# A change to a kernel

A Trainium2 kernel in Tile. Each change is traced through the code before it is run; then its result is given, and at the end why.

## The inputs

From the reference program:

~~~python
D_MODEL = 2048
BATCH = 1
SEQ = 256
DEPTH = 1
DEC_BATCH = 8
DEC_SEQ = 4
PAST_LEN = 2048
PAGE_SIZE = 128
CONV_DIM = D_MODEL // 2
CONV_GROUPS = 8
CONV_WIDTH = 3
SG_DIM = D_MODEL // 2
SG_GROUPS = 8
SG_HEAD = SG_DIM // SG_GROUPS
CHUNK = 128
D_FF = -(-8 * D_MODEL // (3 * 256)) * 256
N_MOD = 6
EPS = 1e-6
IN_SPLITS = (CONV_DIM, CONV_DIM, CONV_DIM, SG_DIM, SG_DIM, D_MODEL, D_MODEL)
IN_COLS = sum(IN_SPLITS)
kernel_name = "hybrid_shortconv_gmlp_decoder_step"
_drawn_inputs = setup_inputs
def setup_inputs(seed: int = 0) -> dict:
    key = jax.random.key(seed)
    ks = jax.random.split(key, 24)
    nrm = lambda k, shape, scale: jax.random.normal(k, shape, jnp.float32) * scale
    L = DEPTH
    return {
        "x_prompt": nrm(ks[0], (BATCH, SEQ, D_MODEL), 1.0),
        "x_sample": nrm(ks[1], (DEC_BATCH, DEC_SEQ, D_MODEL), 1.0),
        "state_conv": nrm(ks[2], (L, DEC_BATCH, CONV_WIDTH - 1, CONV_DIM), 1.0),
        "c_prompt": nrm(ks[3], (BATCH, D_MODEL), 1.0),
        "c_sample": nrm(ks[4], (DEC_BATCH, D_MODEL), 1.0),
        "g_mix": 1.0 + nrm(ks[5], (L, D_MODEL), 0.02),
        "g_ffn": 1.0 + nrm(ks[6], (L, D_MODEL), 0.02),
        "w_ada": nrm(ks[7], (L, D_MODEL, N_MOD * D_MODEL), 0.5 * D_MODEL ** -0.5),
        "b_ada": nrm(ks[8], (L, N_MOD * D_MODEL), 0.02),
        "w_in": nrm(ks[9], (L, D_MODEL, IN_COLS), D_MODEL ** -0.5),
        "w_conv": nrm(ks[10], (L, CONV_WIDTH, CONV_DIM), CONV_WIDTH ** -0.5),
        "g_v": 1.0 + nrm(ks[11], (L, SG_DIM), 0.02),
        "w_sg": nrm(ks[12], (L, SG_GROUPS, CHUNK, CHUNK), CHUNK ** -0.5),
        "b_sg": 1.0 + nrm(ks[13], (L, SG_GROUPS, CHUNK), 0.02),
        "w_pa": nrm(ks[14], (L, CONV_DIM, D_MODEL), CONV_DIM ** -0.5),
        "w_pb": nrm(ks[15], (L, SG_DIM, D_MODEL), SG_DIM ** -0.5),
        "w_out": nrm(ks[16], (L, D_MODEL, D_MODEL), D_MODEL ** -0.5),
        "w_ffn_in": nrm(ks[17], (L, D_MODEL, 2 * D_FF), D_MODEL ** -0.5),
        "w_ffn_out": nrm(ks[18], (L, D_FF, D_MODEL), D_FF ** -0.5),
        "g_final": 1.0 + nrm(ks[19], (D_MODEL,), 0.02),
    }
def setup_inputs(seed=0):
    import zlib
    import numpy as np
    out = dict(_drawn_inputs(seed))
    spreads = {}
    factors = {'g_ffn': 8.0, 'g_v': 7.889, 'b_sg': 24.519, 'g_final': 8.369}
    for name, (base, spread) in spreads.items():
        noise = np.random.default_rng([zlib.crc32(name.encode()), seed]).standard_normal(out[name].shape)
        drawn = base * np.exp(spread * noise) if base else spread * noise
        out[name] = __import__('jax').numpy.asarray(drawn.astype(out[name].dtype))
    for name, factor in factors.items():
        out[name] = (out[name] * factor).astype(out[name].dtype)
    return out
~~~

## The kernel

This version passes the check below. Parts that the changes do not touch are left out, as marked.

~~~python
import contextlib
import functools
import numpy as np
import concourse.bass as bass
from concourse import mybir
F32 = mybir.dt.float32
F32R = mybir.dt.float32r
BF16 = mybir.dt.bfloat16
ALU = mybir.AluOpType
AF = mybir.ActivationFunctionType
P = 128
D = 2048
T = 288
TP = 256
TU = T + 10
NB = 8
NS = 4
NC = 9
DFF = 5632
SLOTS = 92
RAW = 7
LEAD = 12
LAG = 2
SEG = 4
SPB = 4
GK = 0.7978845608028654
GC = 0.044715
EPS = 1e-6
C_BADA, C_GMIX, C_SELK, C_SEL1, C1_END = np.cumsum([0, 96, 16, 18, 9]).tolist()
C_GFFN, C_GFIN, C_WCONV, C_STATE, C_MASK, C_MASKS, C_ID, C2_END = np.cumsum([0, 16, 16, 24, 128, 128, 32, 128]).tolist()
ADA_UNITS = [
    ("a0", (16, 16, 16, 16), 2, 8),
    ("a1", (17, 17, 17, 17), 2, 8),
    ("aC", (18, 18, 2, 2), 3, 2),
    ("aD", (21, 21, 5, 5), 3, 2),
    ("aE", (24, 28, 8, 12), 4, 1),
    ("a2", (32, 36, 40, 44), 4, 1),
    ("a3", (48, 52, 56, 60), 4, 1),
    ("a4", (64, 68, 72, 76), 4, 1),
    ("a5", (80, 84, 88, 92), 4, 1),
]
TB = (0, 128, 160)
SINGLE = 10
FIRST = 16
ROOTLESS = 48
LATER = 48
ON_VECTOR = (2, 5, 7, 9, 10, 12, 14, 18, 19, 22, 23, 26, 27, 30, 32, 35, 37, 41, 43, 45, 47)
XCUT = (0, 1, 2, 6, 10, 14, 16)
STREAMS = {
    "w0": (0, 1, FIRST),
    "wK": (1, 1, FIRST - SINGLE),
    "wA": (0, 2, 8),
    "wB": (2, 3, 4),
    "wX": (5, 3, 4),
    "wS": (1, 7, 2),
    "wC": (2, 6, 2),
    "wD": (8, 8, 2),
    "pa": (0, 8, 2),
    "pb": (0, 8, 2),
# ... lines 60 to 67 left out
def decoder_kernel(tc, d):
    nc = tc.nc
    from contextlib import ExitStack
    with ExitStack() as es:
        def pool(name, bufs=1, **kw):
            return es.enter_context(tc.tile_pool(name=name, bufs=bufs, **kw))
        pc = pool("const")
        pw = pool("wstream")
        pslot = pool("slots", SLOTS)
        ptmp = pool("tmp", 5)
        pps = pool("psum", 4, space=bass.MemoryType.PSUM)
        with tc.manual_schedule(engines={nc.tensor.engine}):
            _body(tc, nc, d, pc, pw, pslot, ptmp, pps)
def _body(tc, nc, d, pc, pw, pslot, ptmp, pps):
    ids = [0]
    def nm(s):
        ids[0] += 1
        return f"{s}_{ids[0]}"
    def const(name, shape, dt=F32):
        return pc.tile(shape, dt, tag=name, name=name)
    def slot(dt=F32, shape=(P, T)):
        return pslot.tile(list(shape), dt, tag="s", name=nm("s"), padded_shape=[P, TU])
    def tmp(n=T):
        return ptmp.tile([P, n], F32, tag="t", name=nm("t"), padded_shape=[P, TU])
    def psmain():
        return pps.tile([P, 512], F32, tag="main", name=nm("pm"), bufs=4)
    def psmisc():
        return pps.tile([P, 512], F32, tag="misc", name=nm("px"), bufs=3)
    V, A, G, PE, SY = nc.vector, nc.scalar, nc.gpsimd, nc.tensor, nc.sync
    ct = const("ct", [P, 16, NC])
    A.dma_start(ct, d["c"])
    cp1 = const("cp1", [P, C1_END])
    A.dma_start(cp1, d["cpack1"])
    cp = const("cp", [P, C2_END])
    bada = cp1[:, C_BADA : C_BADA + 96]
    gmix = cp1[:, C_GMIX : C_GMIX + 16]
    gffn = cp[:, C_GFFN : C_GFFN + 16]
    gfin = cp[:, C_GFIN : C_GFIN + 16]
    wconv = cp[:, C_WCONV : C_WCONV + 24].rearrange("p (m k) -> p m k", k=3)
    state = cp[:, C_STATE : C_STATE + 128].rearrange("p (m b k) -> p m b k", m=8, k=2)
    ident = cp[:, C_ID : C_ID + 128]
    mask = cp[:, C_MASK : C_MASK + 128]
    masks = cp[:, C_MASKS : C_MASKS + 32]
    selk = cp1[:, C_SELK : C_SELK + 18]
    sel1 = cp1[:, C_SEL1 : C_SEL1 + 9]
    x = const("x", [P, 16, T])
    def load_x(i):
        a, b = XCUT[i : i + 2]
        SY.dma_start(x[:, a:b, :], d["x"][:, a:b, :])
    ones = const("ones", [P, P])
    V.memset(ones, 1.0)
    mhalf = const("mhalf", [P, 16])
    V.memset(mhalf, -0.5)
    cs = const("cs", [P, 16, 32])
    V.memset(cs, 0.0)
    ctt = const("ctt", [P, 16, NC])
    A.activation(ctt, ct, AF.Tanh, scale=0.5)
    V.scalar_tensor_tensor(ctt, ctt, 1.0, ct, ALU.add, ALU.mult)
    cs_made = V.tensor_scalar(cs[:, :, :NC], ctt, 0.5, None, ALU.mult)
    mod = const("mod", [P, 96, NC])
    gm1 = const("gm1", [P, 16, NC])
    gm2 = const("gm2", [P, 16, NC])
    zout = const("zout", [P, 8, 18])
    end = const("end", [P, 2, TU - TP])
    G.memset(end, 0.0)
    bada1 = const("bada1", [P, 2])
    class SquareSum:
        def __init__(self):
            self.acc, self.last = None, None
        def add(self, a, cuts=((0, T),)):
            q = tmp() if self.last is not None else ptmp.tile([P, T], F32, tag="acc", name=nm("acc"), bufs=1)
            for o, e in cuts:
                A.activation(q[:, o:e], a[:, o:e], AF.Square)
            if self.last is not None:
                if self.acc is None:
                    self.acc = self.last
                else:
                    V.tensor_tensor(self.acc, self.acc, self.last, ALU.add)
            self.last = q
    def token_rstd(ss, n, half=False, gaps=None):
        got = {}
        V.tensor_tensor(ss.acc, ss.acc, ss.last, ALU.add)
        def fold():
            got["ps"] = psmisc()
            square_sum(got["ps"], ss.acc, True, True)
        steps = [fold, lambda: roots(got, n, half)]
        for f, gap in zip(steps, gaps or (0, 0, 0)):
            if gaps:
                later(f, gap)
            else:
                f()
        return got
    def sums(got, ss, first):
        if first:
            got["ps"] = psmisc()
        square_sum(got["ps"], ss.acc if first else ss.last, first, not first)
    def square_sum(ps, a, first, last):
        for tb, o in enumerate(TB):
            PE.matmul(
                ps[:, tb : tb + 1],
                a[:, o : o + 128],
                ones[:, 0:1],
                start=first and tb == 0,
                stop=last,
                skip_group_check=True,
            )
    def roots(got, n, half):
        ps = got["ps"]
        r = got["r"] = ptmp.tile([P, 3], F32, tag="r", name=nm("r"), bufs=2)
        e = ptmp.tile([P, 3], F32, tag="e", name=nm("e"), bufs=2)
        V.tensor_scalar(e, ps[:, 0:3], 1.0 / n, EPS, ALU.mult, ALU.add)
        G.tensor_tensor(r, e, mhalf[:, 0:3], ALU.pow)
        if half:
            V.tensor_scalar(r, r, 0.5, None, ALU.mult)
    def rstd_bcast(got):
        r, ps = got["r"], psmisc()
        for tb, o in enumerate(TB):
            PE.transpose(ps[:, o : o + P], r[:, tb : tb + 1].to_broadcast([P, P]), ident)
        return ps[:, :T]
    def triple(out, w, a, first, last, turn=False):
        (wh, wl), (ah, al) = w, a
        PE.matmul(out, wh, ah, start=first, stop=False)
        if turn:
            PE.matmul(out, wl, ah, start=False, stop=False)
        end_ = PE.matmul(out, wh, al, start=False, stop=turn and last)
        if not turn:
            end_ = PE.matmul(out, wl, ah, start=False, stop=last)
        counted()
        return end_
    def counted():
        since[0] += 1
        if S.get("paced") is not None:
            S["used"] += 1
            feed()
    lows = []
    def feed(force=False):
        while lows and (force or S["used"] >= lows[0][0]):
            lows.pop(0)[1]()
        while S["feed"] and S["given"] - S["used"] <= S["feed"][0].lead:
# ... lines 207 to 210 left out
            if b.lead > 5:
                lows.append((S["used"] + LAG, low[0]))
            else:
                low[0]()
            S["given"] += len(b.parts) - n
            if len(b.parts) == b.nk * b.nm:
                S["feed"].pop(0)
    def evicted(b, j):
        if S.get("paced") is None:
            return
        f = S["paced"].pop((b.name, b.idx, j), None)
        if f:
            f()
        elif jobs:
            jobs.pop(0)()
    jobs = []
    pending, since = [], [0]
    def later(f, gap=0):
        if not pending:
            since[0] = 0
        pending.append((f, gap))
    def drain(force=False):
        while pending and (force or since[0] >= pending[0][1]):
            since[0] = 0
            pending.pop(0)[0]()
    def behind(a, b):
        tc.add_manual_dep(
            a.ins,
            b.ins.name,
            mybir.DependencyInfo(mybir.DependencyClass.NoSync, mybir.DependencyReason.DATA),
            reason="program order",
        )
    def sam(ap):
        return ap.rearrange("p (b s) -> p b s", s=NS)
    def bc4(ap):
        return ap.unsqueeze(2).to_broadcast([P, NB, NS])
    def split(a, n=T):
        hi = slot(F32R, (P, n))
        A.copy(hi, a)
        lo = slot(F32R, (P, n))
        V.tensor_tensor(lo, a, hi.bitcast(F32), ALU.subtract)
        return hi, lo
    def normed(kt, rb):
        t = slot()
        V.tensor_tensor(t, x[:, kt, :], rb, ALU.mult)
        return t
    def modulate(ks, get, gm, sh0, out):
        hs, his = {}, {}
        def affine(k, t):
            h = tmp()
            hi = slot(F32R)
            A.activation(
                h[:, :TP], t[:, :TP], AF.Identity, bias=mod[:, sh0 + k, 0:1], scale=gm[:, k, 0:1]
            )
            V.tensor_tensor(sam(h[:, TP:]), sam(t[:, TP:]), bc4(gm[:, k, 1:]), ALU.mult)
            V.tensor_tensor(sam(h[:, TP:]), sam(h[:, TP:]), bc4(mod[:, sh0 + k, 1:]), ALU.add)
            A.copy(hi, h)
            hs[k], his[k] = h, hi
        def finish_(k):
            lo = slot(F32R)
            V.tensor_tensor(lo, hs[k], his[k].bitcast(F32), ALU.subtract)
            out[k] = (his[k], lo)
# ... lines 273 to 281 left out
    def residual(m, ps, gt0, prompt_first=False):
        t = tmp()
        def prompt():
            V.scalar_tensor_tensor(
                x[:, m, :TP], ps[:, :TP], mod[:, gt0 + m, 0:1], x[:, m, :TP], ALU.mult, ALU.add
            )
        if prompt_first:
            prompt()
        V.tensor_tensor(sam(t[:, TP:]), sam(ps[:, TP:T]), bc4(mod[:, gt0 + m, 1:]), ALU.mult)
        if not prompt_first:
            prompt()
        V.tensor_tensor(x[:, m, TP:], t[:, TP:], x[:, m, TP:], ALU.add)
    def gelu2(a):
        q = tmp()
        A.activation(q, a, AF.Square)
        V.tensor_scalar(q, q, GC, 1.0, ALU.mult, ALU.add)
        V.tensor_tensor(q, q, a, ALU.mult)
        A.activation(q, q, AF.Tanh, scale=GK)
        V.scalar_tensor_tensor(a, q, 1.0, a, ALU.add, ALU.mult)
    class Step:
        defer = False
        raw = None
        parts = None
    class Ada(Step):
        cur = {}
        def __init__(self, unit, blk):
            self.name, self.fb, self.nq, self.nk = unit
            self.blk = blk
        def load(self):
            self.ks = 1 if self.fb[0] != self.fb[1] else 2 if self.fb[0] != self.fb[2] else 4
            n = self.nk * 512 * self.nq // self.ks
            self.raw = pw.tile([P, n], F32, tag="raw", name=nm("raw"), bufs=RAW, padded_shape=[P, 2048])
            w = 1024 if self.ks == 4 else n
            for o in range(0, n, w):
                SY.dma_start(self.raw[:, o : o + w], d[self.name][self.blk][:, o : o + w])
        def split(self):
            pass
        half = None
        def run(self):
            w, ks = self.nq * 128, self.ks
            if self.blk == 0:
                Ada.cur[self.name] = pps.tile([P, 512], F32, tag="ada", name=nm("ada"), bufs=1)
            acc = Ada.cur[self.name]
            for k in range(self.nk // ks):
                if self.half and 2 * k * ks == self.nk:
                    self.half()
                for j in range(4):
                    kt = self.blk * self.nk + k * ks + j % ks
                    o = (k * 4 + j) * w
                    PE.matmul(
                        acc[32 * j : 32 * j + 32, :w],
                        cs[:, kt, :],
# ... lines 334 to 336 left out
                        tile_position=(0, 32 * j),
                        skip_group_check=True,
                    )
            if (self.blk + 1) * self.nk == 16 and not self.defer:
                self.tail()
        def copied(self):
            w = self.nq * 128
            ev = ptmp.tile([P, 512], F32, tag="ev", name=nm("ev"), bufs=1)
            A.copy(ev[:, :w], Ada.cur[self.name][:, :w])
            return ev
        def tail(self, gap=3):
            ks, acc = self.ks, Ada.cur[self.name]
            if ks == 1:
                return later(lambda: self.turned(acc), gap)
            ev = self.copied()
            def rest():
                ps = psmisc()
                ng, c = 2, 2 * NC
                for q in range(self.nq):
                    PE.matmul(ps[:, c * q : c * q + c], ev[:, 128 * q : 128 * q + 128], selk, start=True, stop=True)
                pv = ps[:, : c * self.nq].rearrange("p (q j i) -> p q j i", j=ng, i=NC)
                for j in range(ng):
                    f, nq = self.fb[j * ks], self.nq
                    V.tensor_tensor(
                        mod[:, f : f + nq, :],
                        pv[:, :, j, :],
                        bada[:, f : f + nq].unsqueeze(2).to_broadcast([P, nq, NC]),
                        ALU.add,
                    )
            later(rest, gap)
        def turned(self, acc):
            ev = ptmp.tile([P, 512], F32, tag="ev", name=nm("ev"), bufs=1)
            V.transpose(ev, acc)
            tv = ev.rearrange("p (b i) -> p b i", i=32)[:, :, :NC]
            runs = [(self.fb[0], 16)] if self.fb[3] == self.fb[0] + 12 else [(self.fb[0], 8), (self.fb[2], 8)]
            o = 0
            for f, n in runs:
                V.tensor_tensor(
                    mod[:, f : f + n, :],
                    tv[:, o : o + n],
                    bada[:, f : f + n].unsqueeze(2).to_broadcast([P, n, NC]),
                    ALU.add,
                )
                o += n
    class Blk(Step):
        def __init__(self, name, idx, rhs, sink):
            self.name, self.idx, self.rhs, self.sink = name, idx, rhs, sink
            self.k0, self.nk, self.nm = STREAMS[name]
        def load(self, a0=0, a1=None):
            n = self.nk * self.nm * 128
            self.raw = self.raw or pw.tile([P, n], F32, tag="raw", name=nm("raw"), bufs=RAW, padded_shape=[P, 2048])
            for a in range(a0, a1 or n, self.cut or n):
                e = min(n, a + (self.cut or n))
                SY.dma_start(self.raw[:, a:e], d[self.name][self.idx][:, a:e])
        cut, width, outer, lead = None, T, False, LEAD
        def split(self, most=99, low=None):
            n = self.nk * self.nm
# ... lines 394 to 396 left out
            for s in range(len(self.parts), n, per):
# ... lines 398 to 402 left out
                hi = pw.tile([P, w], F32R, tag="hi", name=nm("hi"), bufs=SPB, padded_shape=[P, SEG * 128])
                A.copy(hi, self.raw[:, s * 128 : e * 128])
                lo = pw.tile([P, w], F32R, tag="lo", name=nm("lo"), bufs=SPB, padded_shape=[P, SEG * 128])
                sub = functools.partial(
                    V.tensor_tensor, lo, self.raw[:, s * 128 : e * 128], hi.bitcast(F32), ALU.subtract
                )
                if low is None:
                    sub()
                else:
                    low.append(sub)
                for i in range(e - s):
                    self.parts.append((hi[:, i * 128 : i * 128 + 128], lo[:, i * 128 : i * 128 + 128]))
        def run(self):
            if self.outer:
                return self.run_outer()
            for j in range(self.nm):
# ... lines 419 to 428 left out
        def run_outer(self):
            pss = [psmain() for _ in range(self.nm)]
            h = self.nk // 2
            for k0 in (0, h):
                for j, ps in enumerate(pss):
                    for k in range(k0, k0 + h):
                        triple(ps[:, :T], self.parts[j * self.nk + k], self.rhs(self.k0 + k), k == 0, k == self.nk - 1)
            for j, ps in enumerate(pss):
                self.sink(self.idx * self.nm + j, ps)
            drain()
    class OneTile(Blk):
        held = {}
        def run(self):
            a, turn, hooks = self.rhs(self.k0), [], self.hooks
            (ah, al) = a
            for j in range(self.nm):
                if (self.name, j) == ("w0", 0):
                    pss = [psmain() for _ in range(4)]
                    for i, ps in enumerate(pss):
                        PE.matmul(ps[:, :TU], self.parts[i][0], ah, start=True, stop=False)
                    for i, ps in enumerate(pss):
                        PE.matmul(ps[:, :TU], self.parts[i][1], ah, start=False, stop=False)
                if self.name == "wK":
                    ps = OneTile.held.pop(j)
                    triple(ps[:, :TU], self.parts[j], a, False, True, True)
                elif j < 4:
                    ps = pss[j]
                    PE.matmul(ps[:, :TU], self.parts[j][0], al, start=False, stop=True)
                    counted()
                else:
                    ps = psmisc() if SINGLE <= j < FIRST - 4 or j < 6 else psmain()
                    triple(ps[:, :TU], self.parts[j], a, True, j < SINGLE, True)
                if self.name == "wK" or j < SINGLE:
                    self.sink(j, ps)
                    evicted(self, j)
                else:
                    OneTile.held[j - SINGLE] = ps
                drain()
# ... lines 467 to 469 left out
    class KBlk(Blk):
        def run(self):
            if self.idx == 0:
                S["kps"] = [psmain() if j else psmisc() for j in range(self.nm)]
            nb = 16 // self.nk
            for k in range(self.nk):
# ... lines 476 to 482 left out
            if self.idx == nb - 1:
                drain(True)
                for j, ps in enumerate(S.pop("kps")):
                    self.sink(j, ps)
    class Do(Step):
        def __init__(self, f, gap=0):
            self.f, self.gap = f, gap
        def load(self):
            pass
        split = load
        def run(self):
            self.f()
    units = {u[0]: u for u in ADA_UNITS}
    def ada(name):
        u = units[name]
        return [Ada(u, b) for b in range(16 // u[3])]
    S = {}
    wb = const("wb", [P, 288], BF16)
    G.memset(wb, 1.0)
    idle = psmain()
    def warm(n, out=None):
        out = idle if out is None else out
        for _ in range(n):
            PE.matmul(out[:, :T], wb[:, :P], wb, start=True, stop=True)
    def squares1():
        qa, qb = (pw.tile([P, 2048], F32, tag="raw", name=nm("q"), bufs=RAW) for _ in range(2))
        for q in (qa, qb):
            G.memset(q[:, 7 * T : 7 * T + 1], 0.0)
        def part_of(q, o, n):
            return q[:, o * T : (o + n) * T].rearrange("p (k t) -> p k t", t=T)
        q1, q0, q2, q4 = part_of(qa, 0, 4), part_of(qa, 4, 2), part_of(qb, 0, 4), part_of(qb, 4, 2)
        def square(q, a, b):
            return lambda: A.activation(q, x[:, a:b, :], AF.Square)
        def add(o, q):
            return lambda: V.tensor_tensor(o, o, q, ALU.add)
        S["sq"] = q1[:, 0]
        return {
# ... lines 520 to 531 left out
    def sums1():
        got = S["r1"] = {"ps": psmisc()}
        square_sum(got["ps"], S.pop("sq"), True, True)
        roots(got, D, False)
    def norm1():
        ps = rstd_bcast(S["r1"])
        S["rb1"] = ptmp.tile([P, T], F32, tag="rb", name=nm("rb"), bufs=1)
        A.copy(S["rb1"], ps)
        make_h1(0, 2)
    made = {}
    def pre_h1(k0, k1):
        def scaled(k):
            def f():
                made[k] = normed(k, S["rb1"])
            return f
        return Do(lambda: jobs.extend(scaled(k) for k in range(k0, k1)), None)
    def make_h1(k0, k1):
        def scaled(k):
            made[k] = normed(k, S["rb1"])
        def affine(k):
            t, h = made[k], tmp()
            A.activation(h[:, :TP], t[:, :TP], AF.Identity, bias=mod[:, k, 0:1], scale=gm1[:, k, 0:1])
            V.tensor_tensor(sam(h[:, TP:]), sam(t[:, TP:]), bc4(gm1[:, k, 1:]), ALU.mult)
            V.tensor_tensor(sam(h[:, TP:]), sam(h[:, TP:]), bc4(mod[:, k, 1:]), ALU.add)
            made[k] = h
        def high(k):
            hi = slot(F32R)
            A.copy(hi, made[k])
            made[k] = (made[k], hi)
        def low(k):
            h, hi = made.pop(k)
            lo = slot(F32R)
            V.tensor_tensor(lo, h, hi.bitcast(F32), ALU.subtract)
            h1[k] = (hi, lo)
        def job(i):
            def f():
                for at, part in enumerate(parts):
                    if k0 <= i - at < k1:
                        part(i - at)
            return f
        parts = (affine, high, low) if k0 in made or jobs else (scaled, affine, high, low)
        jobs.extend(job(i) for i in range(k0, k1 + len(parts) - 1))
    def do_jobs():
        while jobs:
            jobs.pop(0)()
    h1, xe = {}, {}
    def scaled_tile(k, ev, between=lambda: None):
        ps = psmisc()
        for q in range(2):
            PE.matmul(ps[:, NC * q : NC * q + NC], ev[:, 128 * q : 128 * q + 128], sel1, start=True, stop=True)
        e = end[:, k]
        hi, lo = (slot(F32R, (P, TU)) for _ in range(2))
        xe[k] = (hi, lo)
        V.tensor_scalar(gm1[:, k, :], ps[:, 0:NC], bada1[:, k : k + 1], gmix[:, k : k + 1], ALU.add, ALU.mult)
        A.activation(hi[:, :TP], x[:, k, :TP], AF.Copy, scale=gm1[:, k, 0:1])
        V.tensor_scalar(e[:, T - TP : T - TP + NC], ps[:, NC : 2 * NC], bada[:, k : k + 1], None, ALU.add)
        V.tensor_tensor(sam(e[:, : T - TP]), sam(x[:, k, TP:]), bc4(gm1[:, k, 1:]), ALU.mult)
        A.copy(hi[:, TP:], e)
        between()
        V.scalar_tensor_tensor(
            lo[:, :TP], x[:, k, :TP], gm1[:, k, 0:1], hi[:, :TP].bitcast(F32), ALU.mult, ALU.subtract
        )
        V.tensor_tensor(lo[:, TP:], e, hi[:, TP:].bitcast(F32), ALU.subtract)
        V.tensor_scalar(mod[:, k, :], ps[:, NC : 2 * NC], bada[:, k : k + 1], None, ALU.add)
    def first_tile():
        low = []
        behind(V.tensor_scalar(bada1, bada[:, 16:18], 1.0, None, ALU.add), cs_made)
        ev = a0[1].copied()
        w0.split(1, low)
        warm(2)
        scaled_tile(0, ev, lambda: low[0]())
        w0.split(1)
        S["given"], S["used"] = 8, 0
        S["feed"] = [w0, wK] + wA + wB + wX + wS + wC
    def second_tile():
        ev = a1[1].copied()
        later(lambda: scaled_tile(1, ev), 1)
    def gm_of(k0, k1):
        V.scalar_tensor_tensor(
            gm1[:, k0:k1, :],
            mod[:, 16 + k0 : 16 + k1, :],
            1.0,
            gmix[:, k0:k1].unsqueeze(2).to_broadcast([P, k1 - k0, NC]),
            ALU.add,
            ALU.mult,
        )
    def mk_h1(k0, k1):
        def f():
            gm_of(k0, k1)
            if S.get("paced") is not None:
                return make_h1(k0, k1)
            modulate(range(k0, k1), lambda k: normed(k, S["rb1"]), gm1, 0, h1)
        return Do(f)
    part, raws = {}, {}
    def sinkA(m, ps):
        t = slot(shape=(P, TU) if m < ROOTLESS else (P, T))
        part[m] = t[:, :T]
        w = T
        if m < ROOTLESS:
            raws[m], w = t, TU
        if m not in ON_VECTOR if m < ROOTLESS else m % 2 or m % 8 == 4:
            A.copy(t[:, :w], ps[:, :w])
        else:
            V.tensor_copy(t[:, :w], ps[:, :w])
    def sinkC(m, ps):
        if m not in raws:
            return sinkB(m, ps)
        t = raws.pop(m)
        V.scalar_tensor_tensor(t[:, :TP], ps[:, :TP], t[:, T : T + 1], t[:, :TP], ALU.add, ALU.add)
        rescale(m + 4, V.tensor_tensor(t[:, TP:T], ps[:, TP:T], t[:, TP:T], ALU.add))
    def rescale(m, after):
        if m in raws:
            t = raws[m]
            behind(V.tensor_tensor(t[:, :T], t[:, :T], S["rb1"], ALU.mult), after)
            V.tensor_tensor(sam(t[:, TP:T]), sam(t[:, TP:T]), bc4(t[:, T + 1 : T + NC]), ALU.add)
    def sinkX(m, ps):
        after = sinkB(m, ps)
        if m >= 68:
            rescale(m - 68, after)
    def sinkB(m, ps):
        return V.tensor_tensor(part[m], ps[:, :T], part[m], ALU.add)
# ... lines 653 to 669 left out
    def mix_conv(j):
# ... lines 671 to 673 left out
        V.tensor_copy(zout[:, j, 0:2], z[:, TP - 2 : TP])
        V.tensor_copy(zout[:, j, 2:].rearrange("p (b k) -> p b k", k=2), sam(z[:, TP:])[:, :, 2:])
        zs = ptmp.tile([P, NB, 6], F32, tag="zs", name=nm("zs"), bufs=2)
        behind(V.tensor_copy(zs[:, :, 0:2], state[:, j]), made)
        V.tensor_copy(zs[:, :, 2:], sam(z[:, TP:]))
        o = tmp()
        w = [wconv[:, j, k : k + 1] for k in range(3)]
        V.tensor_scalar(o[:, :TP], z[:, :TP], w[2], None, ALU.mult)
        V.scalar_tensor_tensor(o[:, 1:TP], z[:, : TP - 1], w[1], o[:, 1:TP], ALU.mult, ALU.add)
        V.scalar_tensor_tensor(o[:, 2:TP], z[:, : TP - 2], w[0], o[:, 2:TP], ALU.mult, ALU.add)
        os = sam(o[:, TP:])
        V.tensor_scalar(os, zs[:, :, 2:], w[2], None, ALU.mult)
        V.scalar_tensor_tensor(os, zs[:, :, 1:5], w[1], os, ALU.mult, ALU.add)
# ... lines 687 to 691 left out
    def v_stats():
        S["rv"] = token_rstd(S["accv"], 4096, True, (2, 0))
        S["gv"] = []
        for i in range(4):
            t = slot(shape=(P, 256))
            SY.dma_start(t, d["gv"][:, 256 * i : 256 * i + 256])
            S["gv"].append(t)
    def v_transpose():
        def one(i, tb):
            def f():
                rv = S["rv"]["r"]
                ps = psmisc()
                for q in range(2):
                    a = part[32 + 2 * i + q]
                    PE.transpose(ps[:, 128 * q : 128 * q + 128], a[:, TB[tb] : TB[tb] + 128], ident)
                t = slot(shape=(P, 256))
                V.scalar_tensor_tensor(
# ... lines 709 to 736 left out
    def spatial(g):
        def f():
            i, q = g // 2, g % 2
            sl = slice(128 * q, 128 * q + 128)
            w, b = wsg[i]
            ps = psmisc()
            PE.matmul(ps[:, 0:128], vn[0, i][:, sl], w[:, q, :], start=True, stop=True)
            PE.matmul(ps[:, 128:256], vn[1, i][:, sl], w[:, q, :], start=True, stop=True)
            PE.matmul(ps[:, 256:288], vn[2, i][:, sl], wsg["s"][:, g, :], start=True, stop=True)
            t = tmp()
            V.tensor_tensor(
# ... lines 748 to 752 left out
            V.tensor_tensor(
                sam(t[:, TP:]), sam(ps[:, TP:T]), b[:, q, :NS].unsqueeze(1).to_broadcast([P, NB, NS]), ALU.add
            )
            V.scalar_tensor_tensor(t, t, 0.5, u2[g], ALU.mult, ALU.mult)
            yb[g] = split(t)
            part.pop(24 + g)
            if q:
                wsg.pop(i)
                for tb in range(3):
                    vn.pop((tb, i))
        return Do(f)
    m1, mg = {}, {}
    def sink_pa(m, ps):
        a = part.pop(40 + m)
        V.scalar_tensor_tensor(a, a, 1.0, ps[:, :T], ALU.add, ALU.mult)
        m1[m] = a
    def sink_pb(m, ps):
        b = part.pop(56 + m)
        V.scalar_tensor_tensor(b, b, 1.0, ps[:, :T], ALU.add, ALU.mult)
        a = m1.pop(m)
        V.tensor_tensor(a, a, b, ALU.add)
        mg[m] = split(a)
    def half_gt():
        V.tensor_scalar(mod[:, 32:48, :], mod[:, 32:48, :], 0.5, None, ALU.mult)
    def sink_wo(m, ps):
        residual(m, ps, 32)
# ... lines 779 to 781 left out
        if m == 8:
            V.scalar_tensor_tensor(
                gm2, mod[:, 64:80, :], 1.0, gffn.unsqueeze(2).to_broadcast([P, 16, NC]), ALU.add, ALU.mult
            )
        for k in range(2 * m - 16, 2 * m - 14) if m >= 8 else ():
            a = tmp(TU)
            A.activation(a[:, :TP], x[:, k, :TP], AF.Copy, scale=gm2[:, k, 0:1])
            G.tensor_tensor(sam(a[:, TP:T]), sam(x[:, k, TP:]), bc4(gm2[:, k, 1:]), ALU.mult)
            G.tensor_copy(a[:, T : T + NC], mod[:, 48 + k, :])
            G.memset(a[:, T + NC :], 0.0)
            xg[k] = split(a, TU)
    h2, xg = {}, {}
    def rstd2():
        S["r2"] = token_rstd(S["acc2"], D, gaps=(9, 0))
    def norm2():
        ps = rstd_bcast(S["r2"])
        S["rb2"] = ptmp.tile([P, T], F32, tag="rb", name=nm("rb"), bufs=1)
        A.copy(S["rb2"], ps)
    def mk_h2(k0, k1):
        def f():
            modulate(range(k0, k1), lambda k: normed(k, S["rb2"]), gm2, 48, h2)
        return Do(f)
    act = {}
    def sink_fi(i, ps):
        f, up = i // 2, i % 2
        if not up:
            S["gate"] = ps
            return
        pg = S.pop("gate")
        t = tmp()
        A.activation(t, pg[:, :T], AF.Tanh, scale=0.5)
        V.scalar_tensor_tensor(t, t, 1.0, pg[:, :T], ALU.add, ALU.mult)
        V.scalar_tensor_tensor(t, t, 0.5, ps[:, :T], ALU.mult, ALU.mult)
        act[f] = split(t)
    def sink_fk(i, ps):
        w = ptmp.tile([P, NC], F32, tag="w9", name=nm("w9"), bufs=2)
        A.copy(w, ps[:, T : T + NC])
        t = slot()
        V.tensor_tensor(t, ps[:, :T], S["rb2"], ALU.mult)
        V.tensor_scalar(t[:, :TP], t[:, :TP], w[:, 0:1], None, ALU.add)
        V.tensor_tensor(sam(t[:, TP:]), sam(t[:, TP:]), bc4(w[:, 1:]), ALU.add)
        sink_fi(i, t)
    def sink_fo(q):
        def f(m, ps):
            ending = q == 3 and m == 15
            residual(m, ps, 80, ending)
            if q == 3:
                if m == 0:
                    S["acc3"] = SquareSum()
                S["acc3"].add(x[:, m, :], ((0, TP), (TP, T)) if ending else ((0, T),))
                A.activation(x[:, m, :], x[:, m, :], AF.Copy, scale=gfin[:, m : m + 1])
        return f
    def finish():
        got, acc, keep = {}, S["acc3"], psmain()
        sums(got, acc, True)
        warm(5, keep)
        sums(got, acc, False)
        warm(10, keep)
        roots(got, D, False)
        rb = rstd_bcast(got)
        cuts = (0, 1, 2, 4, 6, 8, 10, 12, 14, 16)
        for i, j in zip(cuts, cuts[1:]):
            v = x[:, i:j, :]
            V.tensor_tensor(v, v, rb.unsqueeze(1).to_broadcast([P, j - i, T]), ALU.mult)
            SY.dma_start(d["o_y"][:, i:j, :], v)
    rh1 = h1.__getitem__
    def at(main, plan):
        out, n = [], 0
        for s in main:
            out.append(s)
            if isinstance(s, Blk):
                n += 1
                out += plan.pop(n, [])
        assert not plan
        return out
    a0, a1, aC, aD, aE = ada("a0"), ada("a1"), ada("aC"), ada("aD"), ada("aE")
    a0[1].defer = a1[1].defer = True
    a0[1].half = lambda: warm(6)
    w0 = OneTile("w0", 0, xe.__getitem__, sinkA)
    wK = OneTile("wK", 0, xe.__getitem__, lambda j, ps: sinkA(SINGLE + j, ps))
    w0.hooks = {6: [a1[0].run], 10: [a1[1].run, second_tile]}
    many = (ROOTLESS - FIRST) // 8
    wA = [Blk("wA", i, (xe if i < many else h1).__getitem__, lambda m, ps: sinkA(FIRST + m, ps)) for i in range((72 - FIRST) // 8)]
    wB = [Blk("wB", i, rh1, lambda m, ps: sinkB(LATER + m, ps)) for i in range((72 - LATER) // 4)]
    wX = [Blk("wX", i, rh1, lambda m, ps: sinkX(LATER + m, ps)) for i in range((72 - LATER) // 4)]
    wS = [Blk("wS", i, rh1, sinkC) for i in range(SINGLE // 2)]
    wC = [Blk("wC", i, rh1, lambda m, ps: sinkC(SINGLE + m, ps)) for i in range((LATER - SINGLE) // 2)]
    for b in wA[:many]:
        b.width = TU
    w0.cut = 512
    w0.lead, wK.lead, wA[0].lead, wA[1].lead = 6, 4, 6, 8
    wA[0].cut = wA[1].cut = wA[2].cut = 1024
    steps = [Do(lambda: warm(24)), a0[0], Do(lambda: warm(8)), a0[1]]
    steps += [Do(first_tile), Do(lambda: warm(6))]
    def root():
        later(sums1, 12)
        later(norm1, 8)
    plan = {4: [Do(root, None)], 5: aC[:2], 6: aC[2:5] + [pre_h1(2, 5)], 7: aC[5:] + [mk_h1(2, 5)]}
    steps += at([w0, wK] + wA, plan)
    steps += at(wB, {2: aD[:4], 3: [pre_h1(5, 8)], 4: aD[4:] + [mk_h1(5, 8)]})
    free = Do(lambda: None, None)
    steps += at(wX + wS + wC, {3: aE[:4], 8: aE[4:8], 13: aE[8:12], 18: aE[12:] + [free, mk_h1(8, 12), mk_h1(12, 16)]})
    def wD(m0, m1):
        return [Blk("wD", i, rh1, sinkD) for i in range(m0 // 2, m1 // 2)]
    first = wD(32, 40)
    first[0].outer = True
    steps2 = first + wD(24, 26) + [Do(v_stats)] + wD(26, 32)
    for j in range(0, 8, 2):
        steps2 += wD(j, j + 2) + wD(8 + j, 10 + j) + wD(16 + j, 18 + j)
    steps2 += wD(40, 44) + [Do(v_transpose)] + wD(44, 72) + [Do(sg_load)]
    sp = {2 + i // 2 + i % 2 * 0: [] for i in range(8)}
    for g in range(8):
        sp[2 + g // 2].append(spatial(g))
    steps2 += at([Blk("pa", i, ya.__getitem__, sink_pa) for i in range(8)], sp)
    steps2 += [Blk("pb", i, yb.__getitem__, sink_pb) for i in range(8)]
    steps2 += [Blk("wo", i, mg.__getitem__, sink_wo) for i in range(16)]
    a2, a3, a4, a5 = ada("a2"), ada("a3"), ada("a4"), ada("a5")
    visits = [a2[:4], a2[4:8], a2[8:12], a2[12:] + [Do(half_gt)]]
    visits += [a3[:4], a3[4:8], a3[8:12], a3[12:], a4[:4], a4[4:8], a4[8:12], a4[12:]]
    steps += at(steps2, dict(zip((2, 7, 12, 17, 22, 26, 30, 34, 39, 44, 49, 54), visits)))
    steps.append(Do(rstd2))
    def ffin(q):
        fi = [Blk("fi", i - 4, h2.__getitem__, lambda j, ps: sink_fi(j + 4, ps)) for i in range(max(4, 22 * q), 22 * q + 22)]
        return fi
    def ffout(q):
        return [Blk(f"f{q}", i, act.__getitem__, sink_fo(q)) for i in range(16)]
    fk = [KBlk("fk", i, xg.__getitem__, sink_fk) for i in range(4)]
    nxt = ffin(1)
    steps += [fk[0], Do(norm2, 7), mk_h2(0, 6), fk[1], mk_h2(6, 11), fk[2], mk_h2(11, 16), fk[3]]
    steps += at(ffin(0) + nxt[:2], {2: a5[:4], 6: a5[4:8], 10: a5[8:12], 14: a5[12:]})
    for q in range(3):
        steps += ffout(q) + nxt[2:]
        nxt = ffin(q + 2) if q < 2 else []
        steps += nxt[:2]
    steps += ffout(3) + [Do(finish, None)]
    AHEAD = RAW
    n = len(steps)
    stream = [s for s in steps if not isinstance(s, Do)]
    pos = {id(s): i for i, s in enumerate(stream)}
    order = list(stream)
    for unit, blk in ((aC[:2], wA[3]), (aC[2:5], wA[4]), (aC[5:], wA[5])):
        order.remove(blk)
        order.insert(order.index(unit[0]), blk)
    head = contextlib.ExitStack()
    head.enter_context(tc.manual_schedule(engines={A.engine, V.engine, SY.engine}))
    for s in stream[:2]:
        s.load()
    w0.load(0, 512)
    load_x(0)
    w0.load(512)
    for s in a1:
        s.load()
    load_x(1)
    wK.load()
    wA[0].load(0, 1024)
    S["paced"] = squares1()
    load_x(2)
    wA[0].load(1024)
    load_x(3)
    wA[1].load(0, 1024)
    load_x(4)
    load_x(5)
    wA[1].load(1024)
    wA[2].load()
    SY.dma_start(cp, d["cpack2"])
    blks = [s for s in stream if isinstance(s, Blk)]
    nxt, cur = 0, 0
    for s in steps:
        if s is free:
            do_jobs()
            feed(True)
            S["paced"] = None
            head.close()
        if isinstance(s, Do):
            if pending and s.gap is not None:
                later(s.run, s.gap)
            else:
                s.run()
            continue
        i = pos[id(s)]
        if i + AHEAD < len(stream):
            order[i + AHEAD].load()
        while (
            nxt < len(blks)
            and blks[nxt].raw is not None
            and nxt <= cur + 1
            and S["paced"] is None
        ):
            blks[nxt].split()
            nxt += 1
        s.run()
        if isinstance(s, Blk):
            cur += 1
            nxt = max(nxt, cur)
def _pack(w, k0, nk, nmt):
    c = w.shape[1]
    b = w[k0 * P : (k0 + nk) * P].reshape(nk, P, c // (nmt * P), nmt, P)
    return np.ascontiguousarray(b.transpose(2, 1, 3, 0, 4)).reshape(c // (nmt * P), P, nmt * nk * P)
def _feat(v):
    return np.ascontiguousarray(v.reshape(-1, P).T)
def kernel(**inputs):
    import concourse.bacc as _bacc
    import concourse.tile as _tile
    from concourse.bass_utils import run_bass_kernel_spmd as _run
    a = {k: np.asarray(v) for k, v in inputs.items()}
    arr = {}
    xall = np.concatenate([a["x_prompt"][0], a["x_sample"].reshape(NB * NS, D)], 0)
    arr["x"] = np.ascontiguousarray(xall.reshape(T, 16, P).transpose(2, 1, 0))
    call = np.concatenate([a["c_prompt"], a["c_sample"]], 0)
    arr["c"] = np.ascontiguousarray(call.reshape(NC, 16, P).transpose(2, 1, 0))
    wsg = a["w_sg"][0]
    tt = np.arange(P)
    mask = (tt[:, None] <= tt[None, :]).astype(np.float32)
    r = np.arange(32)
    masks = np.zeros((P, 32), np.float32)
    masks[96:] = (r[:, None] // NS == r[None, :] // NS) & (r[:, None] <= r[None, :])
    selk = np.zeros((P, 18), np.float32)
    for j in range(4):
        for i in range(NC):
            selk[32 * j + i, NC * (j // 2) + i] = 1
    sel1 = selk[:, :NC] + selk[:, NC:]
    arr["cpack1"] = np.ascontiguousarray(np.concatenate([_feat(a["b_ada"][0]), _feat(a["g_mix"][0]), selk, sel1], 1))
    arr["cpack2"] = np.ascontiguousarray(
        np.concatenate(
            [
                _feat(a["g_ffn"][0]),
                _feat(a["g_final"]),
                a["w_conv"][0].reshape(3, 8, P).transpose(2, 1, 0).reshape(P, 24),
                a["state_conv"][0].reshape(NB, 2, 8, P).transpose(3, 2, 0, 1).reshape(P, 128),
                mask,
                masks,
                np.eye(P, dtype=np.float32),
            ],
            1,
        )
    )
    arr["gv"] = np.ascontiguousarray(np.broadcast_to(a["g_v"][0][None], (P, 1024)))
    arr["bsg"] = np.ascontiguousarray(np.broadcast_to(a["b_sg"][0].reshape(1, 1024), (P, 1024)))
    arr["wsg"] = np.ascontiguousarray(wsg.transpose(2, 0, 1)).reshape(P, 1024)
    ws4 = wsg[:, :NS, :NS].transpose(2, 0, 1)
    arr["wsgs"] = np.ascontiguousarray(np.tile(ws4, (NB, 1, NB))).reshape(32, 256)
    wada = a["w_ada"][0]
    for name, fb, nq, nk in ADA_UNITS:
        w = nq * P
        cols = [wada[:, f * P : f * P + w].reshape(16, P, w) for f in fb]
        if fb[0] == fb[2]:
            t = fb[0] - 16
            c = np.concatenate([wada[:, f * P : f * P + P] for f in (16 + t, t)], 1).reshape(16, P, w)
            s = np.stack([c[j::4] for j in range(4)], 2)
            nk //= 4
        elif fb[0] == fb[1]:
            s = np.stack([c[j % 2 :: 2] for j, c in enumerate(cols)], 2)
            nk //= 2
        else:
            s = np.stack(cols, 2).reshape(16, P, 16, 4, 32).swapaxes(2, 3)
        nb = s.shape[0] // nk
        s = s.reshape(nb, nk, P, 4 * w).transpose(0, 2, 1, 3)
        arr[name] = np.ascontiguousarray(s).reshape(nb, P, nk * 4 * w)
    src = {
# ... lines 1041 to 1045 left out
        "wS": a["w_in"][0][:, : SINGLE * P],
        "wC": a["w_in"][0][:, SINGLE * P : LATER * P],
        "wD": a["w_in"][0],
        "pa": a["w_pa"][0],
# ... lines 1050 to 1065 left out
    for k, v in arr.items():
        d[k] = nc.dram_tensor(f"in_{k}", v.shape, mybir.dt.from_np(v.dtype), kind="ExternalInput").ap()
    for k, s in outs.items():
        d[k] = nc.dram_tensor(k, s, F32, kind="ExternalOutput").ap()
# ... lines 1070 to 1083 left out
~~~

## The check

Each version is built for the chip and then run in the instruction-level simulator with its race detector on. The run must end, and the outputs must be finite and agree with the reference within bounds. A version can fail by a data race, a semaphore race, a deadlock, NaN or inf, wrong values, a read of memory that it has not written, or a refusal by the build. The simulator fills memory that was never written with NaN and refuses most reads of bytes that still belong to an earlier tile. Tile gives a tile its slot at its first write; tiles of one tag take their slots in the order in which the code first writes them, while other ready work may be reordered; a deadlock over slots is found when the kernel is built.

## Change 1, to the kernel above

~~~diff
--- before.py
+++ after.py
@@ -17,8 +17,8 @@
 NS = 4
 NC = 9
 DFF = 5632
-SLOTS = 92
-RAW = 7
+SLOTS = 85
+RAW = 8
 LEAD = 12
 LAG = 2
 SEG = 4
@@ -914,7 +914,7 @@
         nxt = ffin(q + 2) if q < 2 else []
         steps += nxt[:2]
     steps += ffout(3) + [Do(finish, None)]
-    AHEAD = RAW
+    AHEAD = 7
     n = len(steps)
     stream = [s for s in steps if not isinstance(s, Do)]
     pos = {id(s): i for i, s in enumerate(stream)}
~~~

### Trace

1. Hunks in order.
 - `SLOTS = 92` becomes 85. This is the `bufs` of pool "slots", whose one tag "s" is padded to [P, 298] fp32.
 - `RAW = 7` becomes 8. This is the `bufs` of tag "raw" in pool "wstream", padded to 2048 fp32.
 - `AHEAD = RAW` becomes `AHEAD = 7`. This is the load distance in `order[i + AHEAD].load()`, and its value does not change.

2. Space. A slot is 298 × 4 = 1192 bytes, so seven fewer free 8344 bytes per partition. One more raw buffer costs 2048 × 4 = 8192 bytes. The sum falls by about 152 bytes before padding, and SBUF use does not grow in any way that matters.

3. RAW and AHEAD. The users of tag "raw" are `Ada.load`, `Blk.load` and the two tiles of `squares1`. The load sequence is unchanged because AHEAD stays 7, so with eight buffers no first write needs more releases than before. Every wait for a raw buffer becomes weaker or stays the same. `squares1` initialises its two extra columns with `G.memset`, and its rest is partly left out, but nothing there is indexed by RAW. No fault is seen in this part.

4. Which tiles take tag "s"? Early ones are `sinkA` (`t = slot(...)`), `scaled_tile` (hi and lo per k), `normed` (one, transient), and `high` and `low` in `make_h1` (one each). The question is whether 85 holds the greatest number live at one time.

5. Count of `part`. `w0` calls `sinkA(j)` for j < SINGLE = 10, giving 0..9. `wK` gives `SINGLE + j` for 6 columns, 10..15. `wA` has (72 − 16)/8 = 7 blocks of 8, giving 16..71. That is 72 tiles, all written before `wB` starts. `sinkB`, `sinkX`, `sinkC` and `rescale` write in place and take no slot.

6. How long do those 72 live? Tiles 0..47 are in `raws` (m < ROOTLESS), and `sinkC` reads each of them only in `wS` (0..9) and `wC` (10..47). Tiles 48..55 are popped by `sink_pa` through `part.pop(40 + m)`, and 56..71 by `sink_pb` through `part.pop(56 + m)`, much later. So before the first sink of `wS` none of the 72 has had its last access.

7. Count of `h1` at that point. `"wS": (1, 7, 2)` gives k0 = 1, nk = 7, so its right operands are `h1[1]`..`h1[7]`, each a (hi, lo) pair, and `triple` reads both. `h1[0]` and `h1[1]` come from `norm1`, 2..4 from `mk_h1(2, 5)`, and 5..7 from `mk_h1(5, 8)`, placed after the fourth `wB` block. All seven pairs must exist by the first `wS` block: 14 slots. `wX` comes before it and already needs 5..7, while 1..4 still await `wS`.

8. Sum: 72 + 14 = 86. The `xe` pairs end with `wA[3]` and `h1[0]` ends with `wA[6]`, so they are not counted, nor is any transient from `normed`. With 92 slots this leaves six spare, which agrees with the old version passing. With 85 it is one over.

9. Could the order of work rescue it? The 86th first write belongs to one of the `h1[5..7]` tiles. It needs a release from a `part` tile or from an earlier `h1` pair. Releases of `h1[1..4]` come after `wS` or `wC` matmuls, which stand behind the `wX` matmuls that read `h1[5..7]` on the manually ordered TensorE. Releases of `part` come after `sinkC`, `sink_pa` or `sink_pb`, all behind those matmuls too. The vector and scalar queues are manual as well until `head.close()`. The wait is a closed cycle on every schedule.

10. A later place gives a second count. `wD` uses k0 = 8, nk = 8, so `h1[8..15]` takes 16 slots. `first[0]` covers columns from 32, and its operands are needed while the 72 parts are largely unfinished: 88 if none has gone by then. `sinkD` and `mix_conv` are left out in part, so this count is only supporting evidence. Step 8 does not rest on it.

11. Do the hidden lines matter? `Blk.run` is partly left out, but `run_outer` and `OneTile.run` show the operand as `self.rhs(self.k0 + k)`. The constants and the comment-free arithmetic of `sinkA`, `make_h1` and `STREAMS` are printed, and these carry the count.

12. Weighing. The raw change is safe and the space fits. The slot pool is one short of the 86 tiles that must be live when `wX` hands over to `wS`, on every order, and no read or value is reached before that. The forecast is a deadlock over slots, found while the kernel is built.

Verdict before the run: it deadlocks (chance of passing: 4 in 100).

### Result

The version deadlocked.

~~~text
DeadlockException: Deadlock detected!
Tile s_372_1579 (needed by I-1580, InstTensorTensor from kernel.py::564) is waiting for a slot of tag 's' of pool 'slots' (bufs=85); all of that tag's slots are held by s_101_499, s_104_512, s_110_527, s_112_539, s_116_551, s_118_562, s_122_575, s_124_585, s_128_598, s_131_610, s_135_623, s_137_633, s_141_645, s_143_656, s_147_668, s_152_686, s_156_698, s_162_723, s_166_735, s_170_751, s_175_765, s_179_781, s_185_799, s_186_801, s_189_813, s_190_815, s_194_827, s_200_857, s_205_871, s_208_883, s_213_897, s_215_907, s_219_919, s_221_929, s_225_941, s_232_973, s_237_992, s_240_1006, s_242_1012,  [cut]
Tile hi_382_1628 (needed by I-1629, InstTensorCopy from kernel.py::404) is waiting for a slot of tag 'hi' of pool 'wstream' (bufs=4); all of that tag's slots are held by hi_360_1534, hi_370_1568, hi_374_1588, hi_377_1606.
Tile raw_390_1668 (needed by I-1669, InstDMACopy from kernel.py::390) is waiting for a slot of tag 'raw' of pool 'wstream' (bufs=8); all of that tag's slots are held by raw_328_1373, raw_342_1437, raw_343_1443, raw_344_1449, raw_345_1455, raw_347_1463, raw_365_1546, raw_379_1610.
If the tiles on a line above must be live at the same time, raise bufs= for their tag or give some of them another tag.
  line 1070, in kernel: with _tile.TileContext(nc) as tc:
~~~

## Trying a fix

Steps 8 and 9 found it: s_372_1579 is refused at bufs=85 (holder list cut), and `SLOTS = 85` set that off. Step 10's 88 binds next. A repair must supply 88 slots and free the bytes elsewhere, keeping RAW at 8; the one tried here also takes the four `gv` tiles off tag "s".

~~~diff
--- before.py
+++ after.py
@@ -18,5 +18,5 @@
 NC = 9
 DFF = 5632
-SLOTS = 85
+SLOTS = 88
 RAW = 8
 LEAD = 12
@@ -95,5 +95,5 @@
         return pps.tile([P, 512], F32, tag="misc", name=nm("px"), bufs=3)
     V, A, G, PE, SY = nc.vector, nc.scalar, nc.gpsimd, nc.tensor, nc.sync
-    ct = const("ct", [P, 16, NC])
+    ct = gm1 = const("gm1", [P, 16, NC])
     A.dma_start(ct, d["c"])
     cp1 = const("cp1", [P, C1_END])
@@ -115,5 +115,5 @@
         a, b = XCUT[i : i + 2]
         SY.dma_start(x[:, a:b, :], d["x"][:, a:b, :])
-    ones = const("ones", [P, P])
+    ones = const("ones", [P, 1])
     V.memset(ones, 1.0)
     mhalf = const("mhalf", [P, 16])
@@ -121,11 +121,9 @@
     cs = const("cs", [P, 16, 32])
     V.memset(cs, 0.0)
-    ctt = const("ctt", [P, 16, NC])
+    ctt = gm2 = const("gm2", [P, 16, NC])
     A.activation(ctt, ct, AF.Tanh, scale=0.5)
     V.scalar_tensor_tensor(ctt, ctt, 1.0, ct, ALU.add, ALU.mult)
     cs_made = V.tensor_scalar(cs[:, :, :NC], ctt, 0.5, None, ALU.mult)
     mod = const("mod", [P, 96, NC])
-    gm1 = const("gm1", [P, 16, NC])
-    gm2 = const("gm2", [P, 16, NC])
     zout = const("zout", [P, 8, 18])
     end = const("end", [P, 2, TU - TP])
@@ -536,5 +534,5 @@
     def norm1():
         ps = rstd_bcast(S["r1"])
-        S["rb1"] = ptmp.tile([P, T], F32, tag="rb", name=nm("rb"), bufs=1)
+        S["rb1"] = ptmp.tile([P, T], F32, tag="acc", name=nm("rb"), bufs=1)
         A.copy(S["rb1"], ps)
         make_h1(0, 2)
@@ -693,6 +691,7 @@
         S["rv"] = token_rstd(S["accv"], 4096, True, (2, 0))
         S["gv"] = []
+        gv = pw.tile([P, 1024], F32, tag="raw", name=nm("gv"), bufs=RAW, padded_shape=[P, 2048])
         for i in range(4):
-            t = slot(shape=(P, 256))
+            t = gv[:, 256 * i : 256 * i + 256]
             SY.dma_start(t, d["gv"][:, 256 * i : 256 * i + 256])
             S["gv"].append(t)
@@ -796,5 +795,5 @@
     def norm2():
         ps = rstd_bcast(S["r2"])
-        S["rb2"] = ptmp.tile([P, T], F32, tag="rb", name=nm("rb"), bufs=1)
+        S["rb2"] = ptmp.tile([P, T], F32, tag="acc", name=nm("rb"), bufs=1)
         A.copy(S["rb2"], ps)
     def mk_h2(k0, k1):
~~~

88 covers 72 parts plus eight pairs of `h1`. While `gv` holds one raw buffer, seven remain, as before the change. Sharing `acc` with `rb` and reusing `gm1`, `gm2` rests on lifetimes that do not overlap. The three slots cost about 3.6 KB and the sharing returns about 2.7 KB, so SBUF space is tight. Left-out uses of slots or of `ones` are the other risk; a pass is somewhat likelier than not. Chance of passing: 60 in 100.

The patched version passed the check.

The run confirms that 88 slots, with `gv` off tag "s", end the deadlock and that the total fits; it was not run on a chip. It does not show that 88 is the least: "must supply 88" rests partly on left-out `sinkD`, and no run tested the `gv` move or the sharing alone. RAW stays 8, but one buffer is lent to `gv`; `rb` and `acc` can no longer overlap. "the sharing returns about 2.7 KB" includes `ones`.

## Why change 1 failed

Rule, from the message and `SLOTS`: tiles that must be live together cannot outnumber `bufs`. By the staggered `affine, high, low` jobs, `low(6)` takes the 85th slot and `low(7)` needs an 86th, while each holder's release stands behind `wX` on the manually ordered TensorE queue. Before the change, `SLOTS = 92` left room. The build stops, so no program exists.

The trace in hindsight. The forecast was right. Steps 5, 7, 8 and 9 decided it. Step 9 left the waiting tile as one of `h1[5..7]`; the job order makes it the lo of `h1[7]`.

Step 6 is false in "reads each of them only in `wS` (0..9) and `wC` (10..47)". `rescale` also reads and rewrites them: columns 0 to 3 from `sinkX` at m 68 to 71, later ones from earlier `sinkC` calls. No slot is released by that, so the total stands.

Step 10's second shortage, 88 slots, rests partly on `sinkD` and on lines of `mix_conv` that are not printed. No version ran with 86 or 87 slots, so it is neither confirmed nor refuted; the patched version has exactly 88. The result of the change shows the cycle closed in the order that was built; that no other order escapes it rests on step 9. Step 11 quotes `self.rhs(self.k0 + k)` for `OneTile.run` too, which prints `self.rhs(self.k0)`; the count does not depend on it.

To carry over. When a slot count is cut, add up the tiles of the tag that must be live together at each point, above all where one matmul phase hands over to the next. Check that the next release does not wait behind an instruction that needs the missing tile; a manually ordered queue fixes that order.
